# Latent-attention key norms summed by ScalarE accumulators; key selection, step plan and VectorE row shares rearranged

A Trainium2 kernel in raw Bass, reviewed for correctness before it was run.

## The reference

~~~python
import jax, jax.numpy as jnp
from jax import lax
import numpy as np
D_MODEL = 1024
BATCH = 1
SEQ = 512
DEPTH = 1
DEC_BATCH = 8
DEC_SEQ = 8
PAST_LEN = 2048
PAGE_SIZE = 128
ROPE_THETA = 500000.0
EPS = 1e-6
H_A = 8
HKV_A = 2
DH_A = 64
ROT_A = DH_A // 4
H_IDX = 4
D_IDX = 64
ROT_IDX = D_IDX // 4
TOPK_MAX = 256
H_B = 8
DN_B = 64
DR_B = 32
DV_B = 64
D_CQ = 384
D_C = 256
PEER_HEADS = 8
N_KEYS = 128
N_EXPERTS = N_KEYS * N_KEYS
D_KEY = 128
PEER_TOPK = 16
Q_BLOCK = 128
PEER_BLOCK = 128
IN_WIDTHS = (H_A * DH_A, HKV_A * DH_A, HKV_A * DH_A, H_IDX * D_IDX, D_IDX, H_IDX, D_CQ, D_C, DR_B)
IN_OFFSETS = tuple(sum(IN_WIDTHS[:i + 1]) for i in range(len(IN_WIDTHS) - 1))
D_IN = sum(IN_WIDTHS)
D_MIX = H_A * DH_A + H_B * DV_B
kernel_name = "hymba_dsa_mla_peer_step"
def rms_norm(x, g):
    xf = x.astype(jnp.float32)
    y = xf * lax.rsqrt(jnp.mean(xf * xf, axis=-1, keepdims=True) + EPS)
    return (y * g.astype(jnp.float32)).astype(x.dtype)
def rotary(x, pos, n_rot):
    half = n_rot // 2
    inv = ROPE_THETA ** (-jnp.arange(half, dtype=jnp.float32) * 2.0 / n_rot)
    ang = pos[:, None] * inv[None, :]
    ang = ang.reshape((1, ang.shape[0]) + (1,) * (x.ndim - 3) + (half,))
    cos = jnp.cos(ang).astype(x.dtype)
    sin = jnp.sin(ang).astype(x.dtype)
    x1 = x[..., :half]
    x2 = x[..., half:n_rot]
    return jnp.concatenate([x1 * cos - x2 * sin, x2 * cos + x1 * sin, x[..., n_rot:]], axis=-1)
def mixer_inputs(h, pos, w_in, g_q_a, g_k_a, g_k_idx, g_cq, w_uq, g_ckv, g_q_b):
    n, t, _ = h.shape
    qa, ka, va, qi, ki, wi, cq, ckv, kpe = jnp.split(h @ w_in, IN_OFFSETS, axis=-1)
    qa = rotary(rms_norm(qa.reshape(n, t, H_A, DH_A), g_q_a), pos, ROT_A)
    ka = rotary(rms_norm(ka.reshape(n, t, HKV_A, DH_A), g_k_a), pos, ROT_A)
    va = va.reshape(n, t, HKV_A, DH_A)
    qi = rotary(qi.reshape(n, t, H_IDX, D_IDX), pos, ROT_IDX)
    ki = rotary(rms_norm(ki, g_k_idx), pos, ROT_IDX)
    wi = wi * (H_IDX * D_IDX) ** -0.5
    qb = (rms_norm(cq, g_cq) @ w_uq).reshape(n, t, H_B, DN_B + DR_B)
    qb = rms_norm(jnp.concatenate([qb[..., :DN_B], rotary(qb[..., DN_B:], pos, DR_B)], axis=-1), g_q_b)
    ckv = rms_norm(ckv, g_ckv)
    kpe = rotary(kpe, pos, DR_B)
    return qa, ka, va, qi, ki, wi, qb, ckv, kpe
def mla_keys(ckv, kpe, w_uk, w_uv, g_k_b):
    n, s, _ = ckv.shape
    k_nope = jnp.einsum('nsc,chd->nshd', ckv, w_uk.reshape(D_C, H_B, DN_B))
    k_pe = jnp.broadcast_to(kpe[:, :, None, :], (n, s, H_B, DR_B))
    k = rms_norm(jnp.concatenate([k_nope, k_pe], axis=-1), g_k_b)
    v = jnp.einsum('nsc,chd->nshd', ckv, w_uv.reshape(D_C, H_B, DV_B))
    return k, v
def index_scores(qi, wi, ki):
    s = jax.nn.relu(jnp.einsum('nqhd,nld->nqhl', qi, ki).astype(jnp.float32))
    return jnp.einsum('nqh,nqhl->nql', wi.astype(jnp.float32), s)
def attend_selected(q, k_g, v_g, valid):
    n, t = q.shape[:2]
    qg = q.reshape(n, t, HKV_A, H_A // HKV_A, DH_A)
    s = jnp.einsum('nqhgd,nqkhd->nqhgk', qg, k_g).astype(jnp.float32) * DH_A ** -0.5
    s = jnp.where(valid[:, :, None, None, :], s, -jnp.inf)
    p = jax.nn.softmax(s, axis=-1).astype(v_g.dtype)
    return jnp.einsum('nqhgk,nqkhd->nqhgd', p, v_g).reshape(n, t, H_A * DH_A)
def gather_rows(a, i):
    return jax.vmap(lambda ab, ib: ab[ib])(a, i)
def prompt_mixers(h, proj_w, w_uk, w_uv, g_k_b):
    n, s, _ = h.shape
    pos = jnp.arange(s, dtype=jnp.float32)
    qa, ka, va, qi, ki, wi, qb, ckv, kpe = mixer_inputs(h, pos, *proj_w)
    kb, vb = mla_keys(ckv, kpe, w_uk, w_uv, g_k_b)
    n_blk = s // Q_BLOCK
    k_top = min(TOPK_MAX, s // 4)
    key_pos = jnp.arange(s)
    scale_b = (DN_B + DR_B) ** -0.5
    def to_blocks(a):
        return a.reshape((n, n_blk, Q_BLOCK) + a.shape[2:]).swapaxes(0, 1)
    def block(args):
        qa_b, qi_b, wi_b, qb_b, start = args
        qpos = start + jnp.arange(Q_BLOCK)
        causal = key_pos[None, :] <= qpos[:, None]
        sc = jnp.where(causal[None], index_scores(qi_b, wi_b, ki), -jnp.inf)
        _, idx = lax.top_k(sc, k_top)
        out_a = attend_selected(qa_b, gather_rows(ka, idx), gather_rows(va, idx),
                                idx <= qpos[None, :, None])
        sb = jnp.einsum('nqhd,nshd->nhqs', qb_b, kb).astype(jnp.float32) * scale_b
        pb = jax.nn.softmax(jnp.where(causal[None, None], sb, -jnp.inf), axis=-1).astype(vb.dtype)
        out_b = jnp.einsum('nhqs,nshd->nqhd', pb, vb).reshape(n, Q_BLOCK, H_B * DV_B)
        return jnp.concatenate([out_a, out_b], axis=-1)
    starts = jnp.arange(n_blk) * Q_BLOCK
    o = lax.map(block, (to_blocks(qa), to_blocks(qi), to_blocks(wi), to_blocks(qb), starts))
    o = o.swapaxes(0, 1).reshape(n, s, D_MIX)
    return o, ka, va, ki, ckv, kpe
def sample_mixers(h, cache_a_k, cache_a_v, cache_a_kidx, cache_b_ckv, cache_b_kpe, page_table,
                  proj_w, w_uk, w_uv, g_k_b):
    n, t, _ = h.shape
    n_pages = PAST_LEN // PAGE_SIZE
    L = PAST_LEN + t
    pos = PAST_LEN + jnp.arange(t, dtype=jnp.float32)
    qa, ka, va, qi, ki, wi, qb, ckv, kpe = mixer_inputs(h, pos, *proj_w)
    qpos = PAST_LEN + jnp.arange(t)
    k_top = min(TOPK_MAX, L // 4)
    ki_all = jnp.concatenate([cache_a_kidx[page_table].reshape(n, PAST_LEN, D_IDX), ki], axis=1)
    causal = jnp.arange(L)[None, :] <= qpos[:, None]
    sc = jnp.where(causal[None], index_scores(qi, wi, ki_all), -jnp.inf)
    _, idx = lax.top_k(sc, k_top)
    is_past = (idx < PAST_LEN)[..., None, None]
    phys = jax.vmap(lambda pt, lp: pt[lp])(page_table, jnp.minimum(idx // PAGE_SIZE, n_pages - 1))
    off = idx % PAGE_SIZE
    i_new = jnp.clip(idx - PAST_LEN, 0, t - 1)
    k_g = jnp.where(is_past, cache_a_k[phys, off], gather_rows(ka, i_new))
    v_g = jnp.where(is_past, cache_a_v[phys, off], gather_rows(va, i_new))
    out_a = attend_selected(qa, k_g, v_g, idx <= qpos[None, :, None])
    scale_b = (DN_B + DR_B) ** -0.5
    def page_part(phys_pg):
        k, v = mla_keys(cache_b_ckv[phys_pg], cache_b_kpe[phys_pg], w_uk, w_uv, g_k_b)
        s = jnp.einsum('nqhd,nshd->nhqs', qb, k).astype(jnp.float32) * scale_b
        m = s.max(axis=-1)
        p = jnp.exp(s - m[..., None])
        return m, p.sum(axis=-1), jnp.einsum('nhqs,nshd->nhqd', p, v.astype(jnp.float32))
    m_p, l_p, a_p = lax.map(page_part, page_table.T)
    kb_new, vb_new = mla_keys(ckv, kpe, w_uk, w_uv, g_k_b)
    s_n = jnp.einsum('nqhd,nshd->nhqs', qb, kb_new).astype(jnp.float32) * scale_b
    s_n = jnp.where(jnp.tril(jnp.ones((t, t), dtype=bool))[None, None], s_n, -jnp.inf)
    m_n = s_n.max(axis=-1)
    p_n = jnp.exp(s_n - m_n[..., None])
    l_n = p_n.sum(axis=-1)
    a_n = jnp.einsum('nhqs,nshd->nhqd', p_n, vb_new.astype(jnp.float32))
    m = jnp.maximum(m_p.max(axis=0), m_n)
    c_p = jnp.exp(m_p - m)
    c_n = jnp.exp(m_n - m)
    l_tot = (c_p * l_p).sum(axis=0) + c_n * l_n
    acc = (c_p[..., None] * a_p).sum(axis=0) + c_n[..., None] * a_n
    out_b = (acc / l_tot[..., None]).astype(h.dtype).transpose(0, 2, 1, 3).reshape(n, t, H_B * DV_B)
    return jnp.concatenate([out_a, out_b], axis=-1), ka, va, ki, ckv, kpe
def peer_ffn(h2d, w_peer_q, peer_sub_keys, peer_u, peer_v):
    t = h2d.shape[0]
    nb = -(-t // PEER_BLOCK)
    hp = jnp.pad(h2d, ((0, nb * PEER_BLOCK - t), (0, 0))).reshape(nb, PEER_BLOCK, D_MODEL)
    def block(xb):
        q = (xb @ w_peer_q).reshape(PEER_BLOCK, PEER_HEADS, 2, D_KEY // 2)
        s = jnp.einsum('thpd,hpnd->thpn', q, peer_sub_keys).astype(jnp.float32)
        sv, si = lax.top_k(s, PEER_TOPK)
        cand = (sv[:, :, 0, :, None] + sv[:, :, 1, None, :]).reshape(PEER_BLOCK, PEER_HEADS, PEER_TOPK * PEER_TOPK)
        cv, ci = lax.top_k(cand, PEER_TOPK)
        e = (jnp.take_along_axis(si[:, :, 0], ci // PEER_TOPK, axis=-1) * N_KEYS
             + jnp.take_along_axis(si[:, :, 1], ci % PEER_TOPK, axis=-1))
        g = jax.nn.softmax(cv, axis=-1)
        act = jax.nn.gelu(jnp.einsum('td,thkd->thk', xb, peer_u[e]).astype(jnp.float32))
        return jnp.einsum('thk,thkd->td', (g * act).astype(xb.dtype), peer_v[e])
    return lax.map(block, hp).reshape(nb * PEER_BLOCK, D_MODEL)[:t]
def ffn_residual(x1, g_norm_ffn, w_peer_q, peer_sub_keys, peer_u, peer_v):
    h = rms_norm(x1, g_norm_ffn).reshape(-1, D_MODEL)
    return x1 + peer_ffn(h, w_peer_q, peer_sub_keys, peer_u, peer_v).reshape(x1.shape)
def setup_inputs(seed: int = 0) -> dict:
    key = jax.random.key(seed)
    ks = jax.random.split(key, 32)
    f32 = jnp.float32
    n_pages = PAST_LEN // PAGE_SIZE
    n_used = DEC_BATCH * n_pages
    n_phys = n_used + max(1, n_used // 4)
    def nrm(k, shape, scale=1.0):
        return jax.random.normal(k, shape, f32) * scale
    def gain(k, d):
        return 1.0 + 0.05 * jax.random.normal(k, (d,), f32)
    page_table = jax.random.permutation(ks[7], n_phys)[:n_used].reshape(DEC_BATCH, n_pages).astype(jnp.int32)
    return {
        'x_prompt': nrm(ks[0], (BATCH, SEQ, D_MODEL)),
        'x_sample': nrm(ks[1], (DEC_BATCH, DEC_SEQ, D_MODEL)),
        'cache_a_k': nrm(ks[2], (n_phys, PAGE_SIZE, HKV_A, DH_A)),
        'cache_a_v': nrm(ks[3], (n_phys, PAGE_SIZE, HKV_A, DH_A)),
        'cache_a_kidx': nrm(ks[4], (n_phys, PAGE_SIZE, D_IDX)),
        'cache_b_ckv': nrm(ks[5], (n_phys, PAGE_SIZE, D_C)),
        'cache_b_kpe': nrm(ks[6], (n_phys, PAGE_SIZE, DR_B)),
        'page_table': page_table,
        'g_norm_mix': gain(ks[8], D_MODEL),
        'w_in': nrm(ks[9], (D_MODEL, D_IN), D_MODEL ** -0.5),
        'g_q_a': gain(ks[10], DH_A),
        'g_k_a': gain(ks[11], DH_A),
        'g_k_idx': gain(ks[12], D_IDX),
        'g_cq': gain(ks[13], D_CQ),
        'w_uq': nrm(ks[14], (D_CQ, H_B * (DN_B + DR_B)), D_CQ ** -0.5),
        'g_ckv': gain(ks[15], D_C),
        'w_uk': nrm(ks[16], (D_C, H_B * DN_B), D_C ** -0.5),
        'w_uv': nrm(ks[17], (D_C, H_B * DV_B), D_C ** -0.5),
        'g_q_b': gain(ks[18], DN_B + DR_B),
        'g_k_b': gain(ks[19], DN_B + DR_B),
        'w_out': nrm(ks[20], (D_MIX, D_MODEL), D_MIX ** -0.5),
        'g_norm_ffn': gain(ks[21], D_MODEL),
        'w_peer_q': nrm(ks[22], (D_MODEL, PEER_HEADS * D_KEY), D_MODEL ** -0.5),
        'peer_sub_keys': nrm(ks[23], (PEER_HEADS, 2, N_KEYS, D_KEY // 2), (D_KEY // 2) ** -0.5),
        'peer_u': nrm(ks[24], (N_EXPERTS, D_MODEL), D_MODEL ** -0.5),
        'peer_v': nrm(ks[25], (N_EXPERTS, D_MODEL), PEER_HEADS ** -0.5),
    }
def reference(x_prompt, x_sample, cache_a_k, cache_a_v, cache_a_kidx, cache_b_ckv, cache_b_kpe, page_table,
              g_norm_mix, w_in, g_q_a, g_k_a, g_k_idx, g_cq, w_uq, g_ckv, w_uk, w_uv, g_q_b, g_k_b,
              w_out, g_norm_ffn, w_peer_q, peer_sub_keys, peer_u, peer_v):
    proj_w = (w_in, g_q_a, g_k_a, g_k_idx, g_cq, w_uq, g_ckv, g_q_b)
    yp = x_prompt
    ys = x_sample
    for _ in range(DEPTH):
        o_p, pk, pv, pki, pckv, pkpe = prompt_mixers(rms_norm(yp, g_norm_mix), proj_w, w_uk, w_uv, g_k_b)
        yp = ffn_residual(yp + o_p @ w_out, g_norm_ffn, w_peer_q, peer_sub_keys, peer_u, peer_v)
        o_s, sk, sv, ski, sckv, skpe = sample_mixers(rms_norm(ys, g_norm_mix), cache_a_k, cache_a_v, cache_a_kidx,
                                                     cache_b_ckv, cache_b_kpe, page_table, proj_w, w_uk, w_uv, g_k_b)
        ys = ffn_residual(ys + o_s @ w_out, g_norm_ffn, w_peer_q, peer_sub_keys, peer_u, peer_v)
    return (yp, ys, pk, pv, pki, pckv, pkpe, sk, sv, ski, sckv, skpe)
_drawn_inputs = setup_inputs
def setup_inputs(seed=0):
    import zlib
    import numpy as np
    out = dict(_drawn_inputs(seed))
    spreads = {}
    factors = {'g_q_a': 3.614, 'g_cq': 3.957, 'g_q_b': 4.176, 'g_k_b': 3.906}
    for name, (base, spread) in spreads.items():
        noise = np.random.default_rng([zlib.crc32(name.encode()), seed]).standard_normal(out[name].shape)
        drawn = base * np.exp(spread * noise) if base else spread * noise
        out[name] = __import__('jax').numpy.asarray(drawn.astype(out[name].dtype))
    for name, factor in factors.items():
        out[name] = (out[name] * factor).astype(out[name].dtype)
    return out
~~~

## The kernel before

This version passed the check below.

Parts that the change does not touch are left out, as marked.

~~~python
from contextlib import ExitStack
import concourse.bass as bass
from concourse import mybir
F32 = mybir.dt.float32
I32 = mybir.dt.int32
U32 = mybir.dt.uint32
ALU = mybir.AluOpType
ACT = mybir.ActivationFunctionType
AX = mybir.AxisListType.X
ds = bass.ds
P = 128
D = 1024
SEQ = 512
NB, NT = 8, 8
NTOK = NB * NT
PAST = 2048
PAGE = 128
NPG = PAST // PAGE
NPHYS = 160
HA, KVA, DH = 8, 2, 64
HI, DI = 4, 64
HB, DN, DR, DV = 8, 64, 32, 64
DQK = DN + DR
DCQ, DC = 384, 256
PH, NK, DK, TK = 8, 128, 128, 16
WIDTHS = (HA * DH, KVA * DH, KVA * DH, HI * DI, DI, HI, DCQ, DC, DR)
DIN = sum(WIDTHS)
OQA, OKA, OVA, OQI, OKI, OWI, OCQ, OCKV, OKPE = (sum(WIDTHS[:i]) for i in range(9))
KD = D // P
NTILE = SEQ // P + 1
NCOL = NTILE * P
SAMP = SEQ
EPS = 1e-6
NEG = -1e30
TAKEN = -3e38
G = HA // KVA
KTOP_P = min(256, SEQ // 4)
KTOP_S = min(256, (PAST + NT) // 4)
THETA = 500000.0
def group_cols(n, width=512):
    return [(c, min(width, n - c)) for c in range(0, n, width)]
def program(nc, a, o):
    ctx = ExitStack()
    with ctx:
        def sb(name, shape, dt=F32):
            return ctx.enter_context(nc.sbuf_tensor(name, shape, dt))
        def sem(name):
            return ctx.enter_context(nc.semaphore(name))
# ... lines 49 to 63 left out
        SIZE = 44360
        region = sb("region", [P, SIZE])
        class Region:
            def __init__(self, at, end):
                self.at, self.end = at, end
            def view(self, *shape, parts=P, dt=F32):
# ... lines 70 to 78 left out
                if len(shape) > 1:
                    x = x.rearrange(f"p ({' '.join(names)}) -> p {' '.join(names)}", **dict(zip(names, shape)))
                return x
        kept = Region(0, 18580)
        qbT = kept.view(HB, NCOL, parts=DQK)
# ... lines 84 to 91 left out
        KEPT_END = kept.at
# ... lines 93 to 99 left out
        ckvT = work.view(DC // P, P)
        qk_at = work.at
        qb = work.view(HB, DQK)
        kb = work.view(HB, DQK)
        work.at = qk_at
        cur_sq = work.view(2 * HB * DQK)
        up_sq = cur[:, 0:2 * HB * DQK]
# ... lines 107 to 114 left out
        g_ffn = after.view(D)
        skT = after.view(PH, NK)
        iota16 = after.view(TK)
        qabs = after.view(2, HB, NTOK)
# ... lines 119 to 123 left out
        PERS_END = after.at
        HBUF_AT = SIZE - 2 * D
        hbuf = Region(HBUF_AT, HBUF_AT + D).view(D)
        att = Region(PERS_END, HBUF_AT)
        s_cur = att.view(2, SEQ)
        p_cur = att.view(2, SEQ)
        pT = att.view(2, SEQ)
        o_blk = att.view(2, KD, P)
        assert KTOP_P == P and KTOP_S == 8 * 32
        sel = att.view(3, SEQ)
        OT_AT = att.at
        oT = att.view(4, KD, P)
        w_diag = att.view(HI, NTOK)
        early = Region(OT_AT, att.at)
        ukT = early.view(4, DC)
        sk = early.view(PH * 2, DK // 2)
        relus = early.view(HI, SEQ)
        X_END = 7816
        EXTRA = 6
# ... lines 143 to 145 left out
        ring.append(Region(HBUF_AT + D, SIZE).view(D))
        NRING = len(ring)
        late = Region(PERS_END, OT_AT)
        I_ROW_AT = late.at
        sel_s = late.view(NPG + 1, NTOK)
        oT_s = late.view(KD, P)
        i_row = Region(I_ROW_AT, late.at).view(PAST + NT)
        olT = late.view(2, HB, NTOK)
        experts = late.view(NTILE, P, dt=U32)
        gates = late.view(NTILE, P)
        acts = late.view(2, P)
        wts = late.view(2, P)
        accT = late.view(KD, P)
        norm_s = late.view(NPG + 1, HB)
        pe_norm = late.view(NPG + 1)
        m_diag = late.view(NTOK)
        a_diag = late.view(NTOK)
        a_m = late.view(NTOK)
        q_blk = late.view(NTOK)
        oa_s = late.view(P)
        pages_of_c = Region(OT_AT, HBUF_AT)
        c_s = pages_of_c.view(NPG + 1, DC + 1)
        mixer = Region(X_END + EXTRA * D, KEPT_END)
        cT_s = mixer.view(2, 3, P)
        sq_s = mixer.view(2, HB * DN)
        s_s = mixer.view(NPG + 1, NTOK)
        pe_sq = mixer.view(NPG + 1, DR)
        pe_s = mixer.view(NPG + 1, DR)
        o_s = mixer.view(DC)
        m_s = mixer.view(NTOK)
        BESIDE = X_END - 2 * NPG * DI
        X = Region(0, BESIDE)
        h2T = X.view(KD, P)
        qpT = X.view(PH, P)
        sv = X.view(PH, 2, TK)
        si = X.view(PH, 2, TK, dt=U32)
        sif = X.view(PH, 2, TK)
        SPK_AT = X.at
        s_pk = X.view(2 * PH, NK)
        cand = Region(SPK_AT, X_END).view(PH, TK * TK)
        hot = Region(SPK_AT, X_END).view(PH * TK, TK)
        cv = X.view(PH, TK)
        ci = X.view(PH, TK, dt=U32)
        ci2 = X.view(PH, TK, dt=U32)
        cif = X.view(2, PH, TK)
        esel = X.view(2, PH, TK)
        m_gate = X.view(PH)
        X = Region(BESIDE, X_END)
        kidx = [X.view(NPG, DI) for _ in range(2)]
        X = Region(BESIDE, X_END)
        w_q0 = [X.view(D), X.view(D), ring[8], ring[9], ring[10], ring[15]]
        X = Region(0, BESIDE)
# ... lines 198 to 200 left out
        X = Region(0, X_END)
# ... lines 202 to 205 left out
        h_now = ctx.enter_context(nc.psum_tensor("h_now", [P, D], F32))
        ps = [ctx.enter_context(nc.psum_tensor(f"ps{i}", [P, 512], F32)) if i not in (1, 4) else h_now[:, 512 * (i // 4):512 * (i // 4) + 512] for i in range(8)]
# ... lines 208 to 218 left out
        xT_ready = sem("xT_ready")
        proj_done = sem("proj_done")
        cur_ready = sem("cur_ready")
        cur_mean = sem("cur_mean")
        cur_root = sem("cur_root")
        cur_normed = sem("cur_normed")
        cur_turned = sem("cur_turned")
        latents_ready = sem("latents_ready")
        up_done = sem("up_done")
        up_ready = sem("up_ready")
        up_mean = sem("up_mean")
        up_root = sem("up_root")
        up_normed = sem("up_normed")
        up_turned = sem("up_turned")
        tile_kept = sem("tile_kept")
        rows_out = sem("rows_out")
        rows_left = sem("rows_left")
        all_here = sem("all_here")
        S = {n: sem(n) for n in (
            "idx_scored", "idx_relu", "idx_summed", "w_diag", "w_bcast", "compact", "uk_turned", "uk_ready", "q_lat", "qabs_ready",
            "sk_in", "sk_turned", "skT_ready", "w_out_in", "g_ffn_in", "w_q0_in0", "w_q0_in1", "w_q0_in2", "w_used",
            "scored", "biased", "exped", "p_turned", "pT_ready", "attended", "normed_o", "o_turned", "oT_ready", "o_up", "mixed",
            "h_row", "h_turned", "h2T", "q_kept", "routed", "s_kept", "f_centered", "f_exped", "chosen",
            "u_done", "v_scaled", "v_added", "v_mixed", "dotted", "gelu", "wts", "accT", "accT_s", "y_turned", "y_added", "y_out",
            "made", "pe_in", "c_in0", "c_in1", "c_in2", "pe_sq", "c_turned", "c_ready", "nope", "squared", "reduced",
            "b_mean", "b_root", "bm_part", "bm_turned", "bm_diag", "bm_all", "b_centered", "b_exped", "b_weighted", "bo_scaled", "bo_turned", "bo_kept",
            "kidx_in0", "kidx_in1", "i_turned", "i_ready", "i_scored", "i_evac", "i_summed", "i_rows", "i_kept", "i_chosen", "i_back", "sel_kept",
            "k_in", "v_in", "q_blk", "k_turned", "k_ready", "a_scored", "a_evac",
            "am_part", "am_turned", "am_diag", "am_all", "a_centered", "a_exped", "a_weighted", "ao_scaled", "ao_turned", "ao_kept", "v_lat", "lat_kept")}
        landed = [sem(f"landed{r}") for r in range(NRING)]
        block = ctx.enter_context(nc.Block())
        def hold(eng, s, value):
            if value > 0:
                eng.wait_ge(s, value)
        def meet(eng, k):
            eng.drain()
            eng.sem_inc(all_here, 1)
            eng.wait_ge(all_here, 5 * k)
        NCONST = 16 * (12 + HA + KVA)
        UNITS = [(blk, kind, i) for blk in range(4) for kind in "ba" for i in range(8)]
        NU = len(UNITS)
        LAST_B = max(n for n, u in enumerate(UNITS) if u[1] == "b")
        LAG = 22
        GRP = 16
        COLS = [P, P, P, P, P // 2]
        NCOLS = sum(COLS)
        STEPS = NCOLS + LAG + 4
        def tile_of(k):
            t = min(k // P, NTILE - 1)
            return t, k - t * P
        def on_dve(m):
            k = m + LAG
            return m % 2 == 1 and m < SEQ and (112 <= k < 166 or 345 <= k < 480 or k >= SEQ)
        def pe_rows(m):
            return sum(not on_dve(x) for x in range(m))
        def pe_ends(t):
            own = [x for x in range(P * t, P * t + COLS[t]) if not on_dve(x)]
            return own[0], own[-1]
        MB = 2 * (NPG + 4) + 15
        MA, MI, MR, MC, MX = 24, 8, 19, 34, 10
        C_PAGES = [(0, 6), (6, 12), (12, NPG + 1)]
        chain_b = [(f"b{b}", 24 + 51 * b, 24 + 51 * b + 46, MB) for b in range(NB)]
        chain_i = [("idx_in", 78, 79, 1)]
        chain_a = [("c0b", 0, 54, MC), ("r1", 54, 68, MR), ("c1", 68, 108, MC), ("idx", 116, 166, NB * MI), ("rows", 166, 170, 6),
                   ("y0", 170, 172, 3), ("r2", 174, 190, MR), ("c2", 190, 232, MC), ("top1", 232, 260, 24),
                   ("r3", 260, 274, MR), ("c3", 274, 312, MC), ("top2", 312, 352, 40), ("sel", 352, 355, 4), ("a_init", 355, 356, 2), ("y1", 356, 358, 3)]
        at = 364
        for b in range(NB):
            if b == NB - 2:
                chain_a.append(("y2", at, at + 2, 3))
                at += 2
            chain_a.append((f"a{b}", at, at + 14, MA))
            at += 14
        chain_a += [("lat", at, at + 1, 2), ("mixS", at + 2, at + 8, MX), ("r4", at + 8, at + 18, MR), ("c4", at + 18, at + 32, MC),
                    ("y3", 128 * 4 + LAG + 3, 128 * 4 + LAG + 6, 3)]
        plan = [[] for _ in range(STEPS)]
        for chain in (chain_b, chain_i, chain_a):
            end = 0
            for name, first, last, marks in chain:
                assert first >= end, (name, first, end)
                end = last
                for j in range(marks):
                    plan[first + j * (last - first) // marks].append(name)
        def marks(name, j, n):
            steps = [k for k in range(STEPS) for x in plan[k] if x == name]
            return steps[j:j + n]
        weights = [[] for _ in range(STEPS)]
        for t in range(1, NTILE):
            for c, k in enumerate(marks(f"r{t}", 6, KD)):
                weights[k].append(("w", t, c))
        for c, k in enumerate(marks("mixS", 0, KD)):
            weights[k].append(("o", NTILE - 1, c))
        fetched = []
        for k in range(NCOLS + LAG):
            fetched += weights[k]
            if k < NCOLS:
                fetched.append(("u", *tile_of(k)))
            if k >= LAG:
                fetched.append(("v", *tile_of(k - LAG)))
        assert sum(len(x) for x in weights[NCOLS + LAG:]) == 0
        place_of, landing, count = {}, {}, [0] * NRING
        for f, what in enumerate(fetched):
            r = f % NRING
            count[r] += 32 if what[0] == "o" and what[2] < G else 16
            place_of[what], landing[what] = r, count[r]
        def weights_used(what):
            return KD * ((NTILE if what[1] == NTILE - 1 and what[0] == "w" else what[1])) + what[2] + 1
        def advance(k, parts):
            for name in plan[k]:
# ... lines 328 to 332 left out
        def over(parts):
            for name, part in parts.items():
                assert next(part, None) is None and sum(x.count(name) for x in plan) > 0, name
        def unit(n):
            blk, kind, i = UNITS[n]
            nk = (blk + 1) * P
            rows = slice(blk * P, nk)
            if kind == "b":
                return blk, kind, nk, qbT[:, i, rows], kbT[:, i, 0:nk], [vb[:, k, i * DV:(i + 1) * DV] for k in range(blk + 1)], G + i // 2, 64 * (i % 2), DQK ** -0.5
            g, c = i // 2, i % 2
            r = slice(64 * c, 64 * c + 64)
            return blk, kind, nk, qaT[r, g, rows], kaT[r, 0:nk], [va[:, k, c * DH:(c + 1) * DH] for k in range(blk + 1)], g, 64 * c, DH ** -0.5
        @block.sync
        def _(sp):
# ... lines 347 to 359 left out
            def row(name, n):
                return a[name].rearrange("(o d) -> o d", o=1).broadcast_to([P, n])
            sp.dma_start(g_kidx[:], row("g_k_idx", DI)).then_inc(const_in, 16)
            sp.dma_start(g_ckv[:], row("g_ckv", DC)).then_inc(const_in, 16)
# ... lines 364 to 367 left out
            def store(t, dst):
                n = P if dst == "p" else NTOK
                for name, c0, w in (("a_k", OKA, 128), ("a_v", OVA, 128), ("a_kidx", OKI, DI), ("b_ckv", OCKV, DC), ("b_kpe", OKPE, DR)):
                    out = o[f"{dst}_{name}"]
                    rows = out[ds(t * P, P), :] if dst == "p" else out
                    sp.dma_start(rows, cur[0:n, c0:c0 + w]).then_inc(rows_out, 16)
            sp.sem_inc(rows_left, 1)
            with sp.Fori(0, NTILE - 1) as t:
# ... lines 376 to 384 left out
            def load_w_out(dst, c0, w, s):
                for k in range(KVA):
                    rows = a["w_out"][k * G * DH:(k + 1) * G * DH, c0:c0 + w].rearrange("(g d) n -> d g n", g=G)
                    sp.dma_start(dst[k * DH:(k + 1) * DH, 0:G, :], rows).then_inc(s, 16)
                sp.dma_start(dst[:, G:, :], a["w_out"][HA * DH:, c0:c0 + w].rearrange("(c p) n -> p c n", p=P)).then_inc(s, 16)
            def load_w_q0(c, s):
# ... lines 391 to 440 left out
            def index_in():
                load_kidx(0)
                load_kidx(1)
                yield
            def index():
                for b in range(NB):
                    for j in range(MI):
# ... lines 448 to 450 left out
                        yield
            def a_init():
                hold(sp, S["made"], 4)
                ids = pages_of(0)
# ... lines 455 to 470 left out
            def y_store(t):
# ... lines 472 to 476 left out
                yield
            sp.wait_ge(S["made"], 1)
            ids = pages_of(0)
            load_pe(ids, 0)
# ... lines 481 to 524 left out
        def _(act):
# ... lines 526 to 532 left out
            def x_norm(t):
                nc.scalar.activation(xn[:], xall[:, ds(t, 1), :].rearrange("p a d -> p (a d)"), ACT.Square,
                                     accum_out=stat[:, 0:1]).then_inc(x_sum, 1)
                hold(act, x_mean, t + 1)
                nc.scalar.activation(stat[:, 2:3], stat[:, 1:2], ACT.Sqrt).then_inc(x_root, 1)
# ... lines 538 to 602 left out
            def prepare():
# ... lines 604 to 611 left out
                sc(qa_s[:], qaT[:, :, SAMP:SAMP + NTOK], ACT.Copy)
                sc(q_pe[0:DR], qbT[DN:DQK, :, SAMP:SAMP + NTOK], ACT.Copy).then_inc(S["compact"], 1)
                for i in range(2):
                    yield
# ... lines 616 to 636 left out
            def norm(t, junk):
                hold(act, S["mixed"], 2 * t + 2)
                sc(junk, xall[:, t, :], ACT.Square, accum_out=stat[:, 40:41]).then_inc(x_sum, 1)
                yield
                yield
# ... lines 642 to 647 left out
            for n in range(NU):
# ... lines 649 to 651 left out
                sc(p_cur[:, n % 2, 0:nk], s_cur[:, n % 2, 0:nk], ACT.Exp, scale=scale, bias=stat[:, 2 + n % 2:3 + n % 2],
                   accum_out=stat[:, 4 + n % 2:5 + n % 2]).then_inc(S["exped"], 1)
                def keep_p(m):
                    act.wait_ge(S["p_turned"], m + 1)
# ... lines 656 to 660 left out
                if n < 14:
                    next(preparing, None)
                if n % 16 == 4 and n > 16:
                    keep_o(n // 16 - 1)
                if n in (28, 30, 32, 34):
                    next(norming)
            keep_p(NU - 1)
            keep_o(3)
            def route(t, packed=False, started=False):
                if not started:
                    yield from norm(t, h2T[:].rearrange("p c k -> p (c k)"))
# ... lines 672 to 680 left out
                def keep_s(j, bank):
                    act.wait_ge(S["routed"], 4 * t + j + 1)
                    if t:
                        hold(act, S["chosen"], t + 1)
                    rows, x = slice(0, P), 4 * j
                    if packed:
                        rows, x = slice(NTOK * (j // 2), NTOK * (j // 2) + NTOK), 4 * (j % 2)
                    sc(s_pk[rows, x:x + 4, :], ps[bank][rows, :].rearrange("p (h k) -> p h k", h=4), ACT.Copy).then_inc(S["s_kept"], 1)
                for c in range(KD):
                    yield
# ... lines 691 to 693 left out
                keep_s(0, 3)
                yield
                keep_s(1, 5)
                yield
                keep_s(2, 3)
                yield
                keep_s(3, 5)
                yield
            def gate(count, h0=0, h1=PH):
                for _ in range(MC - 3):
                    yield
                act.wait_ge(S["f_centered"], count)
                sc(cv[:, h0:h1], cv[:, h0:h1], ACT.Exp).then_inc(S["f_exped"], 1)
                yield
                yield
                yield
            all_of(route(0, started=True))
            all_of(gate(1, 0, PH // 2))
            def mixer_b(b):
                n0 = (NPG + 1) * b
                for q in range(NPG + 4):
                    if 2 <= q <= NPG + 2:
                        n = n0 + q - 2
                        act.wait_ge(S["nope"], n + 1)
                        hold(act, S["reduced"], n - 1)
                        sc(sq_s[:, n % 2, :], ps[2][:], ACT.Square).then_inc(S["squared"], 1)
                    yield
                    if q <= NPG + 1:
                        n = n0 + q
                        act.wait_ge(S["c_turned"], (NPG + 2) * b + q + 1)
                        if q <= NPG:
                            hold(act, S["nope"], n - 1)
                            sc(cT_s[:, n % 2, 0:2, :], ps[0][:, 0:2 * P].rearrange("p (c k) -> p c k", c=2), ACT.Copy)
                            last = sc(cT_s[0:DR, n % 2, 2, :], ps[0][0:DR, 2 * P:3 * P], ACT.Copy)
                        if q:
                            last = sc(s_s[:, q - 1, :], ps[0][:, 3 * P:3 * P + NTOK], ACT.Copy)
                        last.then_inc(S["c_ready"], 1)
                    yield
                yield
                act.wait_ge(S["b_mean"], b + 1)
                sc(norm_s[:], norm_s[:], ACT.Sqrt).then_inc(S["b_root"], 1)
                for _ in range(7):
                    yield
                act.wait_ge(S["b_centered"], b + 1)
                sc(s_s[:], s_s[:], ACT.Exp, scale=DQK ** -0.5).then_inc(S["b_exped"], 1)
                for _ in range(6):
                    yield
                act.wait_ge(S["bo_turned"], b + 1)
                sc(olT[:, :, :, b * NT:(b + 1) * NT].rearrange("p c h t -> p (c h) t"),
                   ps[2][:, 0:2 * NTOK].rearrange("p (x t) -> p x t", t=NT), ACT.Copy).then_inc(S["bo_kept"], 1)
                yield
            def index():
                act.wait_ge(S["made"], 2)
                for b in range(NB):
                    for j in range(4):
# ... lines 749 to 756 left out
            def index_rows():
# ... lines 758 to 762 left out
                yield
            def chosen_keys():
                yield
                yield
# ... lines 767 to 770 left out
                act.wait_ge(S["i_back"], 3)
                act.wait_ge(S["made"], 3)
                sc(sel_s[0:NT, NPG, :], ps[3][0:NT, 0:NTOK], ACT.Copy).then_inc(S["sel_kept"], 1)
                yield
            def mixer_a(b):
                hold(act, S["a_scored"], 3 * b)
                if b == 0:
                    act.wait_ge(S["made"], 4)
                for c in range(KVA):
                    r = slice(64 * c, 64 * c + 64)
# ... lines 781 to 811 left out
            parts = {f"b{b}": mixer_b(b) for b in range(NB)}
            parts.update({f"a{b}": mixer_a(b) for b in range(NB)})
            parts.update({f"r{t}": route(t, packed=t == 4) for t in range(1, NTILE)})
            parts.update({f"c{t}": gate(t + 2, 0, PH if t < 4 else PH // 2) for t in range(1, NTILE)})
# ... lines 816 to 842 left out
        def _(dve):
# ... lines 844 to 869 left out
            def project(t, following):
# ... lines 871 to 901 left out
                v.tensor_copy(ki2[:].rearrange("p (a d) -> p a d", a=2), cur[:, OKI:OKI + DI].unsqueeze(1).broadcast_to([P, 2, DI]))
                v.tensor_copy(kb[:, :, DN:DQK], cur[:, OKPE:OKPE + DR].unsqueeze(1).broadcast_to([P, HB, DR])).then_inc(cur_normed, 1)
                if following > 1:
                    x_norm(t + 2)
# ... lines 906 to 1006 left out
            def route(t):
                yield from norm(t)
                for _ in range(MR - 4):
                    yield
            def choose_experts(t, h0=0, h1=PH):
                heads = h1 - h0
                count = t + (1 if t or h0 else 0) + 1
                dve.wait_ge(S["s_kept"], 4 * t + 4)
                def top16(values, indices, scores, n):
# ... lines 1016 to 1045 left out
                    yield
                where = [(4 * (x // 8) + x % 4, x // 4 % 2) for x in range(2 * PH)]
                yield from top16(lambda x: sv[:, where[x + 2 * h0][0], where[x + 2 * h0][1], :], lambda x: si[:, where[x + 2 * h0][0], where[x + 2 * h0][1], :], lambda x: s_pk[:, x + 2 * h0, :], 2 * heads)
                v.tensor_tensor(cand[:, h0:h1].rearrange("p h (i j) -> p h i j", i=TK), sv[:, h0:h1, 0, :].unsqueeze(3).broadcast_to([P, heads, TK, TK]),
# ... lines 1050 to 1063 left out
                for half in range(2):
# ... lines 1065 to 1071 left out
                    yield
                    v.tensor_reduce(esel[:, half, h0:h1], hot4, AX, ALU.add)
                    settle()
                    yield
# ... lines 1076 to 1085 left out
                dve.wait_ge(S["f_exped"], count)
                v.tensor_reduce(m_gate[:, h0:h1], cv[:, h0:h1], AX, ALU.add)
                settle()
                v.reciprocal(m_gate[:, h0:h1], m_gate[:, h0:h1])
                settle()
                v.tensor_tensor(gates[:, t, h0 * TK:h1 * TK].rearrange("p (h k) -> p h k", h=heads), cv[:, h0:h1], m_gate[:, h0:h1].unsqueeze(2).broadcast_to([P, heads, TK]), ALU.mult)
                settle()
                yield
            choosing = choose_experts(0, 0, PH // 2)
            for i in range(MC):
                next(choosing)
            for t, banks in ((1, (6, 7)), (2, (0, 1)), (3, (2, 4))):
                mix_add(t, banks)
            v.memset(c_s[:, NPG, :], 0.0)
            v.memset(pe_s[:, NPG, :], 0.0)
            settle()
            v.memset(c_s[:, :, DC:DC + 1], 1.0)
            settle()
            dve.sem_inc(S["made"], 1)
            def mixer_b(b):
                n0 = (NPG + 1) * b
                for q in range(NPG + 4):
                    if q == 0:
                        dve.wait_ge(S["pe_in"], 16 * (NPG + 1) * (b + 1))
                        v.tensor_tensor(pe_sq[:], pe_s[:], pe_s[:], ALU.mult).then_inc(S["pe_sq"], 1)
                        settle()
                        v.tensor_reduce(pe_norm[:], pe_sq[:], AX, ALU.add)
                        settle()
                    if q >= 3:
                        n = n0 + q - 3
                        dve.wait_ge(S["squared"], n + 1)
                        v.tensor_reduce(norm_s[:, q - 3, :], sq_s[:, n % 2, :].rearrange("p (h d) -> p h d", h=HB), AX, ALU.add).then_inc(S["reduced"], 1)
                    yield
                    yield
                settle()
                v.tensor_tensor(norm_s[:], norm_s[:], pe_norm[:].unsqueeze(2).broadcast_to([P, NPG + 1, HB]), ALU.add)
                settle()
                v.tensor_scalar(norm_s[:], norm_s[:], 1.0 / DQK, EPS, ALU.mult, ALU.add).then_inc(S["b_mean"], 1)
                yield
                yield
                dve.wait_ge(S["b_root"], b + 1)
                v.reciprocal(norm_s[:], norm_s[:])
                settle()
                s4 = s_s[:].rearrange("p g (h t) -> p g h t", h=HB)
                v.tensor_tensor(s4, s4, norm_s[:].unsqueeze(3).broadcast_to([P, NPG + 1, HB, NT]), ALU.mult)
                settle()
                yield
                last = s_s[:, NPG, :].rearrange("p (h t) -> p h t", h=HB)
                v.tensor_tensor(last, last, new_keys[:].unsqueeze(1).broadcast_to([P, HB, NT]), ALU.add)
                settle()
                v.tensor_reduce(m_s[:], s_s[:].rearrange("p g c -> p c g"), AX, ALU.max).then_inc(S["bm_part"], 1)
                yield
                yield
                dve.wait_ge(S["bm_turned"], b + 1)
                v.tensor_reduce(stat[0:NTOK, 20:21], ps[2][0:NTOK, 0:P], AX, ALU.max)
                settle()
                v.tensor_scalar(m_diag[0:NTOK, :], ident[0:NTOK, 0:NTOK], stat[0:NTOK, 20:21], None, ALU.mult).then_inc(S["bm_diag"], 1)
                yield
                yield
# ... lines 1145 to 1154 left out
                yield
            def index():
                v.memset(kidxT[:, NPG, :], 0.0)
                settle()
                dve.sem_inc(S["made"], 1)
                for b in range(NB):
                    for _ in range(6):
# ... lines 1162 to 1167 left out
                    yield
                    v.tensor_reduce(i_all[:, :, b * NT:(b + 1) * NT], w_relu[:].rearrange("p g (h t) -> p g t h", h=HI), AX, ALU.add).then_inc(S["i_summed"], 1)
                    settle()
                    yield
            scores = i_row[0:NTOK, :]
            news = i_row[0:NTOK, PAST:PAST + NT]
            def top_keys(r0, r1):
                if r0 == 0:
                    dve.wait_ge(S["i_kept"], 5)
                    v.tensor_tensor(news, news, new_rows[:], ALU.add)
                    settle()
                for _ in range(r0, r1):
                    v.max(stat[0:NTOK, 24:32], scores)
                    settle()
# ... lines 1182 to 1184 left out
                    yield
            def chosen_keys():
                v.tensor_scalar(scores, scores, TAKEN, -NEG, ALU.is_equal, ALU.mult)
                settle()
# ... lines 1189 to 1193 left out
                dve.wait_ge(S["i_back"], 2)
                v.memset(sel_s[:, NPG, :], NEG).then_inc(S["made"], 1)
                yield
                yield
            def a_init():
                dve.wait_ge(S["sel_kept"], 2)
                v.memset(k_s[:, NPG, :], 0.0)
# ... lines 1201 to 1204 left out
                settle()
                dve.sem_inc(S["made"], 1)
                yield
                yield
            def mixer_a(b):
# ... lines 1210 to 1218 left out
                settle()
                v.tensor_reduce(a_m[:], sa_s[:].rearrange("p g c -> p c g"), AX, ALU.max).then_inc(S["am_part"], 1)
                yield
                yield
                dve.wait_ge(S["am_turned"], b + 1)
                v.tensor_reduce(stat[0:NTOK, 22:23], ps[3][0:NTOK, 0:P], AX, ALU.max)
                settle()
                v.tensor_scalar(a_diag[0:NTOK, :], ident[0:NTOK, 0:NTOK], stat[0:NTOK, 22:23], None, ALU.mult).then_inc(S["am_diag"], 1)
# ... lines 1227 to 1238 left out
                yield
            def mix_sample():
                for _ in range(KD + 1):
                    yield
                dve.wait_ge(S["w_used"], KD * NTILE)
                for j, bank in enumerate((3, 5)):
                    x1 = xall[:, NTILE - 1, 512 * j:512 * j + 512]
                    v.tensor_tensor(x1, x1, ps[bank][:], ALU.add).then_inc(S["mixed"], 1)
                yield
            def y_add(t):
                yield
                dve.wait_ge(S["y_turned"], t + 1)
                settle()
                for j, bank in enumerate((3, 5)):
                    n = P if t < NTILE - 1 else NTOK
                    x1 = xall[0:n, t, 512 * j:512 * j + 512]
                    last = v.tensor_tensor(x1, x1, ps[bank][0:n, :], ALU.add)
                last.then_inc(S["y_added"], 1)
                yield
                yield
            parts = {f"b{b}": mixer_b(b) for b in range(NB)}
            parts.update({f"a{b}": mixer_a(b) for b in range(NB)})
            parts.update({f"r{t}": route(t) for t in range(1, NTILE)})
            parts.update({f"c{t}": choose_experts(t, 0, PH if t < 4 else PH // 2) for t in range(1, NTILE)})
            parts.update({f"y{t}": y_add(t) for t in range(4)})
            parts.update(c0b=choose_experts(0, PH // 2, PH), idx=index(), top1=top_keys(0, 12), top2=top_keys(12, 32), sel=chosen_keys(), a_init=a_init(), mixS=mix_sample())
            for k in range(STEPS):
                if k < NCOLS:
                    t, n = tile_of(k)
                    r = place_of["u", t, n]
                    dve.wait_ge(landed[r], landing["u", t, n])
                    if n == 0:
                        settle()
                        v.tensor_copy(h_now[:], hbuf[:])
                        settle()
                    v.scalar_tensor_tensor(ring[r][:], ring[r][:], 1.0, h_now[:], ALU.mult, ALU.mult,
                                           accum_out=acts[:, t % 2, n:n + 1]).then_inc(S["u_done"], 1)
                    if k % GRP == GRP - 1:
                        settle()
                        dve.sem_inc(S["dotted"], 1)
                m = k - LAG
                if 0 <= m < NCOLS and on_dve(m):
                    t, n = tile_of(m)
                    r = place_of["v", t, n]
                    dve.wait_ge(landed[r], landing["v", t, n])
                    settle()
                    v.scalar_tensor_tensor(xall[:, t, :], ring[r][:], wts[:, t % 2, n:n + 1], xall[:, t, :], ALU.mult, ALU.add).then_inc(S["v_mixed"], 1)
                if k % GRP == 2 and 2 < k <= NCOLS + 2:
                    j = k // GRP - 1
                    t, n = tile_of(GRP * j)
# ... lines 1289 to 1297 left out
        def _(pe):
# ... lines 1299 to 1442 left out
            turn_o(3)
            def route(t, packed=False, started=False):
                if not started:
                    for _ in range(4):
# ... lines 1447 to 1490 left out
            def mixer_b(b):
                n0 = (NPG + 1) * b
                cols = slice(b * NT, (b + 1) * NT)
                for q in range(NPG + 4):
# ... lines 1495 to 1503 left out
                    if q <= NPG:
                        if q == 0:
                            pe.wait_ge(S["pe_in"], 16 * (NPG + 1) * (b + 1))
                            if b == 0:
                                pe.wait_ge(S["mixed"], 8)
# ... lines 1509 to 1514 left out
                    if q <= NPG + 1:
                        last.then_inc(S["c_turned"], 1)
                    yield
                    if 0 <= g <= NPG:
# ... lines 1519 to 1521 left out
                        for c in range(2):
                            last = te.matmul(ps[2][:], cT_s[:, m % 2, c, :], w_uk[:, c, :], start=(c == 0), stop=(c == 1))
                        last.then_inc(S["nope"], 1)
                    yield
                for _ in range(4):
# ... lines 1527 to 1548 left out
                yield
            def index():
                for b in range(NB):
                    pe.wait_ge(S[f"kidx_in{b % 2}"], 16 * NPG * (b // 2 + 1))
# ... lines 1553 to 1569 left out
            def index_rows():
# ... lines 1571 to 1577 left out
                yield
            def chosen_keys():
                yield
                pe.wait_ge(S["i_chosen"], 1)
# ... lines 1582 to 1643 left out
            def latent():
# ... lines 1645 to 1651 left out
                yield
            def mix_sample():
                pe.wait_ge(S["lat_kept"], 1)
                for c in range(KD):
# ... lines 1656 to 1706 left out
_INS = ["x_prompt", "x_sample", "cache_a_k", "cache_a_v", "cache_a_kidx", "cache_b_ckv", "cache_b_kpe", "page_table",
        "g_norm_mix", "w_in", "g_q_a", "g_k_a", "g_k_idx", "g_cq", "w_uq", "g_ckv", "w_uk", "w_uv", "g_q_b", "g_k_b",
        "w_out", "g_norm_ffn", "w_peer_q", "peer_sub_keys", "peer_u", "peer_v"]
_OUTS = [("p_y", (SEQ, D)), ("s_y", (NTOK, D)),
         ("p_a_k", (SEQ, 128)), ("p_a_v", (SEQ, 128)), ("p_a_kidx", (SEQ, DI)), ("p_b_ckv", (SEQ, DC)), ("p_b_kpe", (SEQ, DR)),
         ("s_a_k", (NTOK, 128)), ("s_a_v", (NTOK, 128)), ("s_a_kidx", (NTOK, DI)), ("s_b_ckv", (NTOK, DC)), ("s_b_kpe", (NTOK, DR))]
_SHAPES = [(1, SEQ, D), (NB, NT, D), (1, SEQ, KVA, DH), (1, SEQ, KVA, DH), (1, SEQ, DI), (1, SEQ, DC), (1, SEQ, DR),
           (NB, NT, KVA, DH), (NB, NT, KVA, DH), (NB, NT, DI), (NB, NT, DC), (NB, NT, DR)]
def shape_constants():
# ... lines 1716 to 1719 left out
    pos[NTILE - 1, :NTOK] = np.tile(PAST + np.arange(NT, dtype=f), NB)
# ... lines 1721 to 1731 left out
    return {"c_ones": np.ones((P, P), f), "c_new_keys": new_keys, "c_new_rows": new_rows, "c_iota16": np.tile(np.arange(TK, dtype=f), (P, 1)),
            "c_ident": np.eye(P, dtype=f), "c_rope_a": rope(16), "c_rope_b": rope(32), "c_causal": causal}
def kernel(**inputs):
# ... lines 1735 to 1743 left out
    for name, x in arrays.items():
        aps[name] = nc.dram_tensor("in_" + name, x.shape, _mybir.dt.from_np(x.dtype), kind="ExternalInput").ap()
    outs = {n: nc.dram_tensor("out_" + n, s, _mybir.dt.float32, kind="ExternalOutput").ap() for n, s in _OUTS}
# ... lines 1747 to 1750 left out
~~~

## The change

The change takes the per-page reduction of squared key entries off VectorE. ScalarE squares each head's 64 columns of `ps[2]` and lets its accumulator write the sum directly into `norm_s`, so `sq_s` becomes scratch and the `reduced` semaphore goes away. The sample top-k search becomes one chain, `top`, spread over steps 166 to 350 beside routing and expert choice. The `SHARES` table then moves value rows to VectorE in the stretches where ScalarE and TensorE are busiest.

~~~diff
--- before.py
+++ after.py
@@ -166,9 +166,9 @@
         pages_of_c = Region(OT_AT, HBUF_AT)
         c_s = pages_of_c.view(NPG + 1, DC + 1)
         mixer = Region(X_END + EXTRA * D, KEPT_END)
         cT_s = mixer.view(2, 3, P)
-        sq_s = mixer.view(2, HB * DN)
+        sq_s = mixer.view(DN)
         s_s = mixer.view(NPG + 1, NTOK)
         pe_sq = mixer.view(NPG + 1, DR)
         pe_s = mixer.view(NPG + 1, DR)
         o_s = mixer.view(DC)
@@ -239,9 +239,9 @@
             "sk_in", "sk_turned", "skT_ready", "w_out_in", "g_ffn_in", "w_q0_in0", "w_q0_in1", "w_q0_in2", "w_used",
             "scored", "biased", "exped", "p_turned", "pT_ready", "attended", "normed_o", "o_turned", "oT_ready", "o_up", "mixed",
             "h_row", "h_turned", "h2T", "q_kept", "routed", "s_kept", "f_centered", "f_exped", "chosen",
             "u_done", "v_scaled", "v_added", "v_mixed", "dotted", "gelu", "wts", "accT", "accT_s", "y_turned", "y_added", "y_out",
-            "made", "pe_in", "c_in0", "c_in1", "c_in2", "pe_sq", "c_turned", "c_ready", "nope", "squared", "reduced",
+            "made", "pe_in", "c_in0", "c_in1", "c_in2", "pe_sq", "c_turned", "c_ready", "nope", "squared",
             "b_mean", "b_root", "bm_part", "bm_turned", "bm_diag", "bm_all", "b_centered", "b_exped", "b_weighted", "bo_scaled", "bo_turned", "bo_kept",
             "kidx_in0", "kidx_in1", "i_turned", "i_ready", "i_scored", "i_evac", "i_summed", "i_rows", "i_kept", "i_chosen", "i_back", "sel_kept",
             "k_in", "v_in", "q_blk", "k_turned", "k_ready", "a_scored", "a_evac",
             "am_part", "am_turned", "am_diag", "am_all", "a_centered", "a_exped", "a_weighted", "ao_scaled", "ao_turned", "ao_kept", "v_lat", "lat_kept")}
@@ -265,25 +265,30 @@
         STEPS = NCOLS + LAG + 4
         def tile_of(k):
             t = min(k // P, NTILE - 1)
             return t, k - t * P
+        SHARES = [(36, 52, 3, 4), (100, 160, 3, 4), (170, 188, 1, 3), (258, 276, 1, 3), (362, 480, 2, 3), (480, 496, 1, 2), (SEQ, STEPS, 1, 2)]
         def on_dve(m):
             k = m + LAG
-            return m % 2 == 1 and m < SEQ and (112 <= k < 166 or 345 <= k < 480 or k >= SEQ)
+            for k0, k1, part, whole in SHARES:
+                if k0 <= k < k1:
+                    return m < SEQ and m * part % whole < part
+            return False
         def pe_rows(m):
             return sum(not on_dve(x) for x in range(m))
         def pe_ends(t):
             own = [x for x in range(P * t, P * t + COLS[t]) if not on_dve(x)]
             return own[0], own[-1]
         MB = 2 * (NPG + 4) + 15
         MA, MI, MR, MC, MX = 24, 8, 19, 34, 10
         C_PAGES = [(0, 6), (6, 12), (12, NPG + 1)]
-        chain_b = [(f"b{b}", 24 + 51 * b, 24 + 51 * b + 46, MB) for b in range(NB)]
+        chain_b = [(f"b{b}", 24 + 56 * b, 24 + 56 * b + 50, MB) for b in range(NB)]
         chain_i = [("idx_in", 78, 79, 1)]
-        chain_a = [("c0b", 0, 54, MC), ("r1", 54, 68, MR), ("c1", 68, 108, MC), ("idx", 116, 166, NB * MI), ("rows", 166, 170, 6),
-                   ("y0", 170, 172, 3), ("r2", 174, 190, MR), ("c2", 190, 232, MC), ("top1", 232, 260, 24),
-                   ("r3", 260, 274, MR), ("c3", 274, 312, MC), ("top2", 312, 352, 40), ("sel", 352, 355, 4), ("a_init", 355, 356, 2), ("y1", 356, 358, 3)]
-        at = 364
+        chain_t = [("top", 166, 350, 64)]
+        chain_a = [("c0b", 0, 34, MC), ("r1", 36, 52, MR), ("c1", 52, 98, MC), ("idx", 100, 160, NB * MI), ("rows", 160, 165, 6),
+                   ("y0", 165, 168, 3), ("r2", 170, 188, MR), ("c2", 188, 240, MC), ("r3", 258, 276, MR), ("c3", 276, 350, MC),
+                   ("sel", 351, 354, 4), ("a_init", 354, 355, 2), ("y1", 355, 357, 3)]
+        at = 361
         for b in range(NB):
             if b == NB - 2:
                 chain_a.append(("y2", at, at + 2, 3))
                 at += 2
@@ -291,9 +296,9 @@
             at += 14
         chain_a += [("lat", at, at + 1, 2), ("mixS", at + 2, at + 8, MX), ("r4", at + 8, at + 18, MR), ("c4", at + 18, at + 32, MC),
                     ("y3", 128 * 4 + LAG + 3, 128 * 4 + LAG + 6, 3)]
         plan = [[] for _ in range(STEPS)]
-        for chain in (chain_b, chain_i, chain_a):
+        for chain in (chain_b, chain_i, chain_t, chain_a):
             end = 0
             for name, first, last, marks in chain:
                 assert first >= end, (name, first, end)
                 end = last
@@ -714,10 +719,11 @@
                 for q in range(NPG + 4):
                     if 2 <= q <= NPG + 2:
                         n = n0 + q - 2
                         act.wait_ge(S["nope"], n + 1)
-                        hold(act, S["reduced"], n - 1)
-                        sc(sq_s[:, n % 2, :], ps[2][:], ACT.Square).then_inc(S["squared"], 1)
+                        for h in range(HB):
+                            last = sc(sq_s[:], ps[2][:, h * DN:(h + 1) * DN], ACT.Square, accum_out=norm_s[:, q - 2, h:h + 1])
+                        last.then_inc(S["squared"], 1)
                     yield
                     if q <= NPG + 1:
                         n = n0 + q
                         act.wait_ge(S["c_turned"], (NPG + 2) * b + q + 1)
@@ -1110,14 +1116,11 @@
                         v.tensor_tensor(pe_sq[:], pe_s[:], pe_s[:], ALU.mult).then_inc(S["pe_sq"], 1)
                         settle()
                         v.tensor_reduce(pe_norm[:], pe_sq[:], AX, ALU.add)
                         settle()
-                    if q >= 3:
-                        n = n0 + q - 3
-                        dve.wait_ge(S["squared"], n + 1)
-                        v.tensor_reduce(norm_s[:, q - 3, :], sq_s[:, n % 2, :].rearrange("p (h d) -> p h d", h=HB), AX, ALU.add).then_inc(S["reduced"], 1)
-                    yield
-                    yield
+                    yield
+                    yield
+                dve.wait_ge(S["squared"], (NPG + 1) * (b + 1))
                 settle()
                 v.tensor_tensor(norm_s[:], norm_s[:], pe_norm[:].unsqueeze(2).broadcast_to([P, NPG + 1, HB]), ALU.add)
                 settle()
                 v.tensor_scalar(norm_s[:], norm_s[:], 1.0 / DQK, EPS, ALU.mult, ALU.add).then_inc(S["b_mean"], 1)
@@ -1260,9 +1263,9 @@
             parts.update({f"a{b}": mixer_a(b) for b in range(NB)})
             parts.update({f"r{t}": route(t) for t in range(1, NTILE)})
             parts.update({f"c{t}": choose_experts(t, 0, PH if t < 4 else PH // 2) for t in range(1, NTILE)})
             parts.update({f"y{t}": y_add(t) for t in range(4)})
-            parts.update(c0b=choose_experts(0, PH // 2, PH), idx=index(), top1=top_keys(0, 12), top2=top_keys(12, 32), sel=chosen_keys(), a_init=a_init(), mixS=mix_sample())
+            parts.update(c0b=choose_experts(0, PH // 2, PH), idx=index(), top=top_keys(0, 32), sel=chosen_keys(), a_init=a_init(), mixS=mix_sample())
             for k in range(STEPS):
                 if k < NCOLS:
                     t, n = tile_of(k)
                     r = place_of["u", t, n]
~~~

## The check

The check is the build for the chip, then a run in the instruction-level simulator with its race detector on. The run must end, and the outputs must be finite and agree with the reference within bounds. The ways it can end:

A. it passes
B. a data race: two accesses to the same memory (SBUF, PSUM or DRAM) that nothing orders, a PSUM bank conflict among them
C. a semaphore race: a wait that different increments can meet, or an increment or clear that is not ordered with a wait and can change what the wait sees
D. deadlock or hang: instructions wait on each other for ever, whether the build finds the cycle, the simulator stops, or the run times out
E. NaN or inf turns up in an output or on the way
F. wrong values: finite, but they differ from the reference by more than the check allows
G. a read of memory that was never written or still holds another tile's data, or an access out of bounds
H. the build refuses the kernel: no space, an operand or instruction that the hardware rules do not allow, or a check of the builder such as low-precision accumulation
I. the chip stops the program with an error

## The review, before the run

**Squares and norms.** For `2 <= q <= NPG + 2`, ScalarE writes `norm_s[:, q - 2, h:h + 1]`, which covers pages 0 to 16 and heads 0 to 7. All 17 × 8 columns are therefore written, and nothing is left uninitialised. `last.then_inc(S["squared"], 1)` gives one increment per page, 17 per batch and 136 in all. VectorE waits for `(NPG + 1) * (b + 1)`, which matches. ScalarE's last square falls at mark 36 and the VectorE wait at mark 40, so the plan adds no cycle. The increment sits on the eighth activation of an in-order engine. The passing version already does this with `cT_s` and `c_ready`.

**Reuse of `norm_s`.** Batch b+1 overwrites it from ScalarE while VectorE may have used it for batch b. ScalarE passes `act.wait_ge(S["b_centered"], b + 1)` first, and VectorE reaches that increment only after the `s4` multiply and a `settle()`. For b=0, `norm_s` lies over the old `sel`. ScalarE's first write follows `nope`, and TensorE gets there only after `mixed >= 8`, so the attention readers are finished.

**PSUM.** `ps[2]` is read in eight slices before `squared` rises. The count per page is unchanged, so TensorE's reuse of the bank sees the same values. The later transpose into `ps[2]` follows `bm_part`, which follows the new VectorE wait.

**`sq_s` scratch.** This place deserves the least trust. Eight activations per page write the same 64 columns with no wait between them. Nobody reads the result, and one in-order engine does all the writing, so the final bytes do not matter. VectorE code here does put `settle()` between overlapping memsets of `c_s`. A detector that counts same-engine write-after-write as unordered would therefore object.

**Layout.** `s_s`, `pe_sq`, `pe_s`, `o_s` and `m_s` move down 960 words and now end at 17288. All of them stay inside the old span 13960 to 18248. Apart from VectorE's memset of `pe_s[:, NPG, :]`, which follows its `mix_add` calls, their first writers come after `made >= 1` or `mixed >= 8`, as before.

**`top` beside routing.** 32 rounds at two marks make 64, which matches the old 24 + 40. `rows` has its last mark at step 164, and `top` starts at 166 behind `i_kept >= 5`. `i_row` takes 2056 of the 2112 words under `sel_s` and `oT_s`, and neither is written before `sel` at 351. The last `top` mark is at step 347. It uses `stat` columns 24 to 31; the visible neighbours use 20, 22 and 40. It touches no PSUM.

**Plan.** Every chain satisfies `first >= end`. `c1`, `c2`, `c3` and `c4` end at 98, 240, 350 and 507, ahead of the tiles that start at 128, 256, 384 and 512. `r3` starts at 258, after `h_now` is copied at 256, so `hbuf` is free. `b7` ends at 466, before `lat` at 475.

**Row shares.** The earliest VectorE row is m=14 at step 36, and its weights are made at step 18. Group j's weights come at step 16j+18, and row m runs at m+22, so they always come first. `settle()` precedes each row update of `xall`. The last VectorE rows of tiles 0, 1 and 2 come before `y0`, `y1` and `y2`.

TensorE's first rows become 129 for tile 1 and 385 for tile 3; formerly every tile began on an even row kept by TensorE. `pe_ends` computes this generally. Code not shown that keyed a wait on the first column of a tile or group could break. `pe_rows` and `pe_ends` suggest the counts are derived.

**Numerics.** Sums of 64 fp32 squares move between engines, which is harmless. The ScalarE page's `out = func(scale * in + bias)` with an accumulator output covers the new form, and the kernel already uses `accum_out` without clearing the target.

Chances: A 66%, B 16%, C 2%, D 5%, E 1%, F 6%, G 1%, H 2%, I 1%.

Forecast: A.

## The result

The version failed with a data race.

~~~text
RaceCondition: Single-core race (core 0)
WRITE(region) without proper synchronization with prior op WRITE(region) which is Activation instruction #365, but this WRITE is only synchronized with Activation instructions through #359.
Prior Instruction I-11814 : ACT Activation wait:S[nope]>=1 out=[dt.float32@region_set+14728:[[44360, 128], [1, 64]], dt.float32@region_set+37156:[[44360, 128], [1, 1]]] in=[dt.float32@ps2_set:[[512, 128], [1, 64]], 0, 1, 0] func=ActivationFunctionType.Square 
Current Instruction I-11815 : ACT Activation out=[dt.float32@region_set+14728:[[44360, 128], [1, 64]], dt.float32@region_set+37157:[[44360, 128], [1, 1]]] in=[dt.float32@ps2_set+64:[[512, 128], [1, 64]], 0, 1, 0] func=ActivationFunctionType.Square 
~~~

## The repair

A later version passed the same check. Against the failing version:

~~~diff
--- before.py
+++ after.py
@@ -161,19 +161,19 @@
         m_diag = late.view(NTOK)
         a_diag = late.view(NTOK)
         a_m = late.view(NTOK)
         q_blk = late.view(NTOK)
         oa_s = late.view(P)
         pages_of_c = Region(OT_AT, HBUF_AT)
         c_s = pages_of_c.view(NPG + 1, DC + 1)
         mixer = Region(X_END + EXTRA * D, KEPT_END)
         cT_s = mixer.view(2, 3, P)
-        sq_s = mixer.view(DN)
+        sq_s = mixer.view(HB, DN)
         s_s = mixer.view(NPG + 1, NTOK)
         pe_sq = mixer.view(NPG + 1, DR)
         pe_s = mixer.view(NPG + 1, DR)
         o_s = mixer.view(DC)
         m_s = mixer.view(NTOK)
         BESIDE = X_END - 2 * NPG * DI
         X = Region(0, BESIDE)
         h2T = X.view(KD, P)
         qpT = X.view(PH, P)
@@ -715,19 +715,19 @@
             all_of(route(0, started=True))
             all_of(gate(1, 0, PH // 2))
             def mixer_b(b):
                 n0 = (NPG + 1) * b
                 for q in range(NPG + 4):
                     if 2 <= q <= NPG + 2:
                         n = n0 + q - 2
                         act.wait_ge(S["nope"], n + 1)
                         for h in range(HB):
-                            last = sc(sq_s[:], ps[2][:, h * DN:(h + 1) * DN], ACT.Square, accum_out=norm_s[:, q - 2, h:h + 1])
+                            last = sc(sq_s[:, h, :], ps[2][:, h * DN:(h + 1) * DN], ACT.Square, accum_out=norm_s[:, q - 2, h:h + 1])
                         last.then_inc(S["squared"], 1)
                     yield
                     if q <= NPG + 1:
                         n = n0 + q
                         act.wait_ge(S["c_turned"], (NPG + 2) * b + q + 1)
                         if q <= NPG:
                             hold(act, S["nope"], n - 1)
                             sc(cT_s[:, n % 2, 0:2, :], ps[0][:, 0:2 * P].rearrange("p (c k) -> p c k", c=2), ACT.Copy)
                             last = sc(cT_s[0:DR, n % 2, 2, :], ps[0][0:DR, 2 * P:3 * P], ACT.Copy)
~~~

## Which parts matter

Each of these was run through the same check:

- only the part of the repair at lines 170 to 170 (from `sq_s = mixer.view(DN)`) of the failing version: was refused by the build ("AssertionError: activation free size mismatch: AP[0] has 512 elements per partition, AP[1] has 64 elements per partition /   line 529, in program: @block.scalar /   line 846, in _: advance(k, parts)")
- only the part of the repair at lines 724 to 724 (from `last = sc(sq_s[:], ps[2][:, h * DN:(h + 1) * DN], ACT.Square, accum_ou`) of the failing version: was refused by the build ("IndexError: too many indices for AP: access pattern is 2-dimensional, but 3 were indexed /   line 529, in program: @block.scalar /   line 846, in _: advance(k, parts)")

## Why

**The fault.** The change shrinks the scratch to one head's width, `sq_s = mixer.view(DN)`, and then has eight activations write all of it in turn:

`last = sc(sq_s[:], ps[2][:, h * DN:(h + 1) * DN], ACT.Square, accum_out=norm_s[:, q - 2, h:h + 1])`

No wait stands between the trips of `for h in range(HB)`. The only wait is `act.wait_ge(S["nope"], n + 1)` before the loop, and the only increment is on the eighth activation. Each of trips 1 to 7 therefore writes the same 64 columns as the trip before it, and nothing makes it wait for that trip to complete.

**How the message comes about.** `mixer` starts at `X_END + EXTRA * D` = 7816 + 6144 = 13960. `cT_s` takes 2 × 3 × 128 = 768 words, so `sq_s` starts at 14728. Both instructions in the report write `region_set+14728` with 64 elements.

The prior one carries `wait:S[nope]>=1`, so n = 0, which means b = 0 and q = 2. It reads `ps2_set` from column 0, which is h = 0. The current one reads `ps2_set+64`, which is h = 1, and has no wait.

Their accumulator outputs, 37156 and 37157, are different words, so the overlap is the scratch alone. The detector credits the second activation with ScalarE's work only through #359, while the first is #365. Program order between these two ScalarE instructions does not count as synchronization for it.

The former code had one activation per page, alternated two buffers with `sq_s[:, n % 2, :]`, and held on `reduced` before reusing one. The change removed the second buffer and the hold, and multiplied the writers by eight.

**The repair.** `sq_s = mixer.view(HB, DN)` gives each head its own 64 words, and `sq_s[:, h, :]` makes each activation write its own share. The eight writes of a page are then disjoint and need no order.

This removes the overlap rather than adding a wait. It does not hide the accesses from the detector.

The next page writes the same eight slices again. Visible code orders that write after `nope` for its page. That `nope` in turn follows `squared` of the page before, if TensorE waits for it before refilling `ps[2]`. That TensorE line is left out, so this link is inferred; the repaired version passed with it.

The two halves cannot be separated. The view alone was refused with "activation free size mismatch", 512 elements against 64. The index alone was refused with "too many indices for AP". Neither reached the simulator, so they show only that the halves belong together.

The rest of the change needed no repair: `SHARES`, the merged `top` chain, the new step plan, the `accum_out` into `norm_s` and the single wait on `squared`. All of it stands unchanged in the version that passed.

**Not settled.** The report names only the first pair. That the other trips and pages would be reported too follows from the code but was not run. A semaphore wait between the eight activations, with the small scratch kept, would be another repair; it was not run.

## On a chip

Probably only the checker objects: the change removes the one visible reader of `sq_s`, and the sums go to separate columns of `norm_s`, so the order in which the scratch bytes land should not reach an output. The overlap itself is plausible on a chip, since the Trainium skill's page "ScalarE: Activation LUTs" gives about 93 ns of overlap between back-to-back ACTIVATEs. No run on a chip is shown, and part of the kernel is left out.

## The review in hindsight

The review found the exact place, called it the one that "deserves the least trust", and wrote that a detector counting same-engine write-after-write as unordered "would therefore object". It still chose A and gave B 16%.

The step that went wrong is "one in-order engine does all the writing, so the final bytes do not matter". That answers whether the values are right. Case B asks whether anything orders the two accesses, and no wait or increment lies between the trips. In-order issue was taken as ordering without a line of code to show it.

The visible code pointed the other way. VectorE's `v.memset(c_s[:, NPG, :], 0.0)` and `v.memset(c_s[:, :, DC:DC + 1], 1.0)` overlap in one column, and a `settle()` separates them. The disjoint memsets of `c_s` and `pe_s` follow each other with none. The review cited the overlapping pair and then set it aside.

Its comfort from `cT_s` and `c_ready` covers only the increment on the last instruction. The two `cT_s` copies write disjoint columns, so they are no precedent for eight writes to one place.

## What to carry to other kernels

When one instruction is split into several that each need a throwaway output, give each its own slice or put a wait between them. The detector here reported two writes by one engine to the same bytes although no visible code reads them. Off TensorE, check same-engine write-after-write separately from whether the values matter, and do not count program order as synchronization there. If a change drops a double buffer together with the semaphore that guarded its reuse, list every remaining writer of those bytes and name the wait between each pair.
